# Sharing the first-factor one-hot batches among the Vector, Scalar and GpSimd engines, and splitting the last gate-table store so that a gate load can start earlier

A Trainium2 kernel in raw Bass, reviewed for correctness before it was run.

## The reference

~~~python
import math, functools
import jax, jax.numpy as jnp
from jax import lax
import numpy as np
D_MODEL = 1024
BATCH = 1
SEQ = 1024
DEPTH = 1
N_META = 16
MIX_WIDTH = D_MODEL
MIX_A = MIX_WIDTH // 2
MIX_B = MIX_WIDTH - MIX_A
N_POOL_GROUPS = 4
POOL_GROUP_DIM = MIX_A // N_POOL_GROUPS
POOL_WINDOWS = (2, 4, 8, 16)
N_CONV_HEADS = 8
CONV_WIDTH = 3
MIX_IN = MIX_A + 3 * MIX_B
N_PEER_HEADS = 8
N_KEYS = 128
N_EXPERTS = N_KEYS * N_KEYS
D_QUERY = 256
D_QUERY_HALF = D_QUERY // 2
PEER_TOPK = 16
TOKEN_BLOCK = 128
EPS = 1e-6
kernel_name = "hymba_pool_shortconv_peer_layer"
def rmsnorm(x, g):
    xf = x.astype(jnp.float32)
    y = xf * lax.rsqrt(jnp.mean(xf * xf, axis=-1, keepdims=True) + EPS)
    return (y * g.astype(jnp.float32)).astype(x.dtype)
def causal_pool_minus_self(u, window):
    L = u.shape[1]
    uf = u.astype(jnp.float32)
    c = jnp.cumsum(uf, axis=1)
    c_shift = jnp.pad(c, ((0, 0), (window, 0), (0, 0)))[:, :L]
    count = jnp.minimum(jnp.arange(1, L + 1), window).astype(jnp.float32)
    mean = (c - c_shift) / count[None, :, None]
    return (mean - uf).astype(u.dtype)
def pool_mixer(a, pool_w, pool_scale):
    B, L, _ = a.shape
    groups = a.reshape(B, L, N_POOL_GROUPS, POOL_GROUP_DIM)
    pooled = jnp.stack([causal_pool_minus_self(groups[:, :, g], POOL_WINDOWS[g])
                        for g in range(N_POOL_GROUPS)], axis=2)
    y = jnp.einsum('blgc,gcd->blgd', pooled, pool_w)
    return y.reshape(B, L, MIX_A) * pool_scale
def short_conv_mixer(b_gate, c_gate, val, conv_w):
    u = c_gate * val
    L = u.shape[1]
    up = jnp.pad(u, ((0, 0), (CONV_WIDTH - 1, 0), (0, 0)))
    conv = up[:, 0:L] * conv_w[0]
    for k in range(1, CONV_WIDTH):
        conv = conv + up[:, k:k + L] * conv_w[k]
    return b_gate * conv
def peer_retrieve(xn, w_query, sub_keys):
    T = xn.shape[0]
    q = (xn @ w_query).reshape(T, N_PEER_HEADS, 2, D_QUERY_HALF)
    s = jnp.einsum('thpc,hpkc->thpk', q.astype(jnp.float32), sub_keys.astype(jnp.float32))
    s1, i1 = lax.top_k(s[:, :, 0], PEER_TOPK)
    s2, i2 = lax.top_k(s[:, :, 1], PEER_TOPK)
    cand_s = (s1[..., :, None] + s2[..., None, :]).reshape(T, N_PEER_HEADS, PEER_TOPK * PEER_TOPK)
    cand_i = (i1[..., :, None] * N_KEYS + i2[..., None, :]).reshape(T, N_PEER_HEADS, PEER_TOPK * PEER_TOPK)
    top_s, pos = lax.top_k(cand_s, PEER_TOPK)
    idx = jnp.take_along_axis(cand_i, pos, axis=-1)
    gates = jax.nn.softmax(top_s, axis=-1)
    return idx, gates
def peer_experts(xn, idx, gates, expert_u, expert_v):
    T, D = xn.shape
    HK = N_PEER_HEADS * PEER_TOPK
    pad = (-T) % TOKEN_BLOCK
    xb = jnp.pad(xn, ((0, pad), (0, 0))).reshape(-1, TOKEN_BLOCK, D)
    ib = jnp.pad(idx.reshape(T, HK), ((0, pad), (0, 0))).reshape(-1, TOKEN_BLOCK, HK)
    gb = jnp.pad(gates.reshape(T, HK), ((0, pad), (0, 0))).reshape(-1, TOKEN_BLOCK, HK)
    def block(args):
        xblk, iblk, gblk = args
        u = expert_u[iblk]
        v = expert_v[iblk]
        act = jax.nn.gelu(jnp.einsum('tkd,td->tk', u, xblk).astype(jnp.float32), approximate=False)
        return jnp.einsum('tk,tkd->td', (gblk * act).astype(v.dtype), v)
    out = lax.map(block, (xb, ib, gb))
    return out.reshape(-1, D)[:T].astype(xn.dtype)
def setup_inputs(seed: int = 0) -> dict:
    key = jax.random.key(seed)
    ks = jax.random.split(key, 16)
    f32 = jnp.float32
    nrm = lambda k, shape, scale: jax.random.normal(k, shape, f32) * scale
    gain = lambda k, shape: 1.0 + 0.02 * jax.random.normal(k, shape, f32)
    return {
        "x": jax.random.normal(ks[0], (BATCH, SEQ, D_MODEL), f32),
        "meta_tokens": nrm(ks[1], (N_META, D_MODEL), 1.0),
        "norm_mix_g": gain(ks[2], (DEPTH, D_MODEL)),
        "w_in": nrm(ks[3], (DEPTH, D_MODEL, MIX_IN), D_MODEL ** -0.5),
        "pool_w": nrm(ks[4], (DEPTH, N_POOL_GROUPS, POOL_GROUP_DIM, POOL_GROUP_DIM), POOL_GROUP_DIM ** -0.5),
        "pool_scale": 1.0 + 0.1 * jax.random.normal(ks[5], (DEPTH, MIX_A), f32),
        "conv_w": nrm(ks[6], (DEPTH, CONV_WIDTH, MIX_B), CONV_WIDTH ** -0.5),
        "norm_a_g": gain(ks[7], (DEPTH, MIX_A)),
        "norm_b_g": gain(ks[8], (DEPTH, MIX_B)),
        "w_out": nrm(ks[9], (DEPTH, MIX_WIDTH, D_MODEL), MIX_WIDTH ** -0.5),
        "norm_ffn_g": gain(ks[10], (DEPTH, D_MODEL)),
        "w_query": nrm(ks[11], (DEPTH, D_MODEL, N_PEER_HEADS * D_QUERY), D_MODEL ** -0.5),
        "sub_keys": nrm(ks[12], (DEPTH, N_PEER_HEADS, 2, N_KEYS, D_QUERY_HALF), D_QUERY_HALF ** -0.5),
        "expert_u": nrm(ks[13], (DEPTH, N_EXPERTS, D_MODEL), D_MODEL ** -0.5),
        "expert_v": nrm(ks[14], (DEPTH, N_EXPERTS, D_MODEL), 0.5),
        "norm_final_g": gain(ks[15], (D_MODEL,)),
    }
def reference(x, meta_tokens, norm_mix_g, w_in, pool_w, pool_scale, conv_w, norm_a_g, norm_b_g,
              w_out, norm_ffn_g, w_query, sub_keys, expert_u, expert_v, norm_final_g):
    B = x.shape[0]
    meta = jnp.broadcast_to(meta_tokens.astype(x.dtype)[None], (B, N_META, D_MODEL))
    h = jnp.concatenate([meta, x], axis=1)
    for layer in range(DEPTH):
        xn = rmsnorm(h, norm_mix_g[layer])
        proj = xn @ w_in[layer]
        a = proj[..., :MIX_A]
        b_gate = proj[..., MIX_A:MIX_A + MIX_B]
        c_gate = proj[..., MIX_A + MIX_B:MIX_A + 2 * MIX_B]
        val = proj[..., MIX_A + 2 * MIX_B:]
        ya = rmsnorm(pool_mixer(a, pool_w[layer], pool_scale[layer]), norm_a_g[layer])
        yb = rmsnorm(short_conv_mixer(b_gate, c_gate, val, conv_w[layer]), norm_b_g[layer])
        h = h + jnp.concatenate([ya, yb], axis=-1) @ w_out[layer]
        if layer == DEPTH - 1:
            h = h[:, N_META:]
        Bh, Lh, _ = h.shape
        xf = rmsnorm(h, norm_ffn_g[layer]).reshape(Bh * Lh, D_MODEL)
        idx, gates = peer_retrieve(xf, w_query[layer], sub_keys[layer])
        h = h + peer_experts(xf, idx, gates, expert_u[layer], expert_v[layer]).reshape(Bh, Lh, D_MODEL)
    return rmsnorm(h, norm_final_g)
_drawn_inputs = setup_inputs
def setup_inputs(seed=0):
    import zlib
    import numpy as np
    out = dict(_drawn_inputs(seed))
    spreads = {}
    factors = {'meta_tokens': 2.734,
     'norm_a_g': 30.076,
     'norm_b_g': 31.472,
     'norm_final_g': 23.553,
     'norm_ffn_g': 16.868}
    for name, (base, spread) in spreads.items():
        noise = np.random.default_rng([zlib.crc32(name.encode()), seed]).standard_normal(out[name].shape)
        drawn = base * np.exp(spread * noise) if base else spread * noise
        out[name] = __import__('jax').numpy.asarray(drawn.astype(out[name].dtype))
    for name, factor in factors.items():
        out[name] = (out[name] * factor).astype(out[name].dtype)
    return out
~~~

## The kernel before

This version passed the check below.

Parts that the change does not touch are left out, as marked.

~~~python
import concourse.bass as bass
from concourse import mybir
from concourse.alu_op_type import AluOpType as ALU
from contextlib import ExitStack
import numpy as np
FP32 = mybir.dt.float32
U32 = mybir.dt.uint32
BF16 = mybir.dt.bfloat16
ACT = mybir.ActivationFunctionType
AX = mybir.AxisListType
P = 128
D = 1024
KD = D // P
SEQ, META = 1024, 16
GW = 256
GT = GW // P
GRPS = SEQ // GW
COLS = GW + META
TILES = SEQ // P
NG = 4
HEADS, KEYS, TOPK = 8, 128, 16
HP = 2 * HEADS
HK = HEADS * TOPK
EPS = 1e-6
LOWEST = -3.0e38
BASE = (0, 256, 512, 768)
DENSE_TILES = 4
DT = DENSE_TILES * P
GATHERED = TILES - DENSE_TILES
GATHERED_RANK = {0: 0, 3: 1, 6: 2, 7: 3}
SCATTER_RANK = 1
DENSE_RANK = {2: 0, 4: 1, 5: 2}
TABLED = len(DENSE_RANK)
DENSE_PLACE = {SCATTER_RANK: 0, **{r: 1 + t for r, t in DENSE_RANK.items()}}
TILE = [BASE[r // GT] // P + r % GT for r in range(TILES)]
DENSE_TILE = [TILE[r] for r in DENSE_PLACE]
GATHERED_TILE = [TILE[r] for r in GATHERED_RANK]
DENSE_OF = [[r for r in DENSE_PLACE if r // GT == n] for n in range(GRPS)]
SUB = 2 * P
WSLOTS = 4
RING = 8
PAIRS = 4
CAND = 64
HOTS = 8
HOTBUFS = 3
BATCHES = TABLED * P // HOTS
CHUNK = 32
STAGES = 2
CHUNKS = DT // CHUNK
FIRST_CHUNK = P // CHUNK
TABLE_CHUNKS = CHUNKS - FIRST_CHUNK
ZEROED = 4
GJ = 4
HALF_GROUPS = KEYS // GJ
VJ = 8
GROUPS = KEYS // VJ
SUMS = 2 * DENSE_TILES
USLOTS = 4
GSLOTS = VJ + 2
EARLY = GSLOTS
BETWEEN = 6
ROUTES_AFTER = 3
AFTER_BATCH = [8 * x + 5 for x in range(BETWEEN)]
FILL = [[(f"conv{g}", 4.0) for g in range(4)] + [("gate", gate), ("y", y), ("outp", outp), ("query", query)]
        for gate, y, outp, query in ((0.0, 0.0, 0.0, 0.0), (4.0, 22.0, 10.0, 68.0), (4.0, 22.0, 10.0, 68.0), (0.0, 15.0, 0.0, 66.0))]
HOT_FILL = 1.0
DENSE_SPEED = 1.0
FIRST_FILL = 42.0
KEYS_ROWS = 3
def program(nc, hT, x_rows, w_all, sub_keys, pool_w, small, rows_g, expert_u, expert_v, uT, out):
    h2_d = nc.dram_tensor("h2_scratch", (TILES, P, D), FP32, kind="Internal").ap()
    xf_d = nc.dram_tensor("xf_scratch", (TILES, P, D), FP32, kind="Internal").ap()
    xfT_d = nc.dram_tensor("xfT_scratch", (P, KD, DT), FP32, kind="Internal").ap()
    g_d = nc.dram_tensor("gate_tables", (HALF_GROUPS, P, CHUNKS, GJ * CHUNK), FP32, kind="Internal").ap()
# ... lines 75 to 109 left out
    ROWS = [("u", 0), ("u", 1), ("v", 0), ("u", 2), ("v", 1), ("u", 3), ("v", 2), ("v", 3)]
    first_row = {s: HK * i for i, s in enumerate(ROWS)}
    LAST_ROW = HK * len(ROWS)
    ctx = ExitStack()
    with ctx:
        def sb(name, shape, dt=FP32):
            return ctx.enter_context(nc.sbuf_tensor(name, shape, dt))
        def sem(name):
            return ctx.enter_context(nc.semaphore(name))
        ARENA = 34528
# ... lines 120 to 128 left out
        SQ = 12288 + 2 * KD * COLS
        sq, h2b = at(SQ, KD, COLS), at(SQ, GT, D)
        PROJ = SQ + KD * COLS
# ... lines 132 to 134 left out
        REST = PROJ + 20 * COLS + D
# ... lines 136 to 191 left out
        psum = ctx.enter_context(nc.psum_tensor("pairs", [P, PAIRS, 1024], FP32))
# ... lines 193 to 236 left out
        exped = sem("exped")
        row_in = [sem(f"row_in{i}") for i in range(RING)]
        rows_used = sem("rows_used")
        gelu_done = sem("gelu_done")
        h3_ready = sem("h3_ready")
        root_done = sem("root_done")
        out_ready = sem("out_ready")
        out_kept = sem("out_kept")
        s_shifted = sem("s_shifted")
        s_exped = sem("s_exped")
        s_gates = sem("s_gates")
        zero_ready = sem("zero_ready")
        zeroed = sem("zeroed")
        scattered = sem("scattered")
        d_shifted = sem("d_shifted")
        d_exped = sem("d_exped")
        d_gates = sem("d_gates")
        turned = sem("turned")
        turned_out = sem("turned_out")
        hot_first = sem("hot_first")
        hot_gated = sem("hot_gated")
        table_full = sem("table_full")
        table_out = sem("table_out")
        table_kept = [sem(f"table_kept{i}") for i in range(STAGES)]
        first_kept = sem("first_kept")
        xfT_in = sem("xfT_in")
        u_in = [sem(f"u_in{i}") for i in range(USLOTS)]
        v_in = [sem(f"v_in{i}") for i in range(VJ)]
        g_in = [sem(f"g_in{i}") for i in range(2)]
        s_full = sem("s_full")
        act_ready = sem("act_ready")
        w_ready = sem("w_ready")
        o_full = sem("o_full")
        o_added = sem("o_added")
        d_h2_in = sem("d_h2_in")
# ... lines 272 to 283 left out
        LAST_STEP = len(steps)
        ACT_STEPS = evictor.count("act")
        COST = {"keys": 6.8, "cands": 1.4, "pairs": 6.2, "digits": 3.7, "pick": 5.4, "keep": 1.2, "spread": 1.5, "route": 1.0, "row": 1.35}
        PLACES_US = 10.0
# ... lines 288 to 290 left out
        def ranking_of_two(r, keys):
            one, two = ranking_of(r), ranking_of(r + 1)
            return one[:8] + two[:keys] + one[8:] + two[keys:]
        plan, to_rank, ranked = {}, [], set()
        rows, since_digits = 0, 0.0
        def take(us):
            nonlocal rows, since_digits
# ... lines 298 to 316 left out
        TURN_US, QUERY_US = 17.0, 14.2
# ... lines 318 to 375 left out
        for i, (unit, c) in enumerate(zip(late, cost)):
# ... lines 377 to 383 left out
            else:
                order.append(unit)
            if held and done + 2 < len(items) and all(k == "sum" for k, _, _ in items[done:done + 3]):
                order.append(held.pop())
            if i < first_fill:
                continue
            share = (c - cost[first_fill]) / (cost[-1] - cost[first_fill])
            until = min(len(items), VJ + int((len(items) - VJ) * share * DENSE_SPEED))
            order += items[done:until]
            done = until
        order += items[done:]
        for t in reversed(range(DENSE_TILES)):
            at_item = order.index(("sum", GROUPS - 1, min(2 * t + 3, SUMS - 1)))
            order.insert(at_item + 1, ("dense_out", t, 0))
        order.append(("finish", tail, 0))
        beside = {x: [] for x in range(KEYS)}
        x, early = 0, [t for t in range(2) if first_row["u", t] + HK <= rows]
        for kind, a, b in order:
            if kind == "gate":
                x = a
            elif kind == "row" and (a + 1) % HK == 0 and ROWS[a // HK][0] == "u":
                if early is None:
                    beside[x].append(("dots", ROWS[a // HK][1]))
                else:
                    early.append(ROWS[a // HK][1])
            elif kind == "digits":
                beside[x].append(("places", a))
            elif kind == "keys" and (a, b) == (TILES - 1, 3):
                beside[x] += [("exp", 0)] + [("dots", t) for t in early]
                early = None
            elif kind == "keep" and a == TILES - 1:
                beside[x].append(("exp", 1))
            elif kind == "total":
                beside[x].append(("root", a))
            elif kind == "finish":
                beside[x].append(("store", a))
            elif kind == "sum" and a == GROUPS - 1 and b % 2 == 1:
                beside[x].append(("dense_root", b // 2))
        block = ctx.enter_context(nc.Block())
        @block.sync
        def _(sp):
            def load_x(n):
                if n >= 2:
                    sp.wait_ge(pe_step, full(("query", n - 2, 3)))
                    if DENSE_OF[n - 2]:
                        sp.wait_ge(xfT_kept[n - 2], 16 * len(DENSE_OF[n - 2]))
                sp.dma_start(xnT[n % 2][:, :, 0:GW], hT[:, :, BASE[n] + META:BASE[n] + COLS]).then_inc(xT_loaded[n], 16)
            loads = [0]
            def load_w():
                k = loads[0]
                loads[0] += 1
                if k >= WSLOTS:
                    _, by, count = uses[k - WSLOTS]
                    sp.wait_ge(pe_step if by == "step" else w_freed, count)
# ... lines 438 to 447 left out
            for n in range(GRPS):
                for i in range(20 if n + 1 < GRPS else 18):
                    load_w()
                    if i == 0 and 2 <= n + 1 < GRPS:
                        load_x(n + 1)
            sp.wait_ge(pe_step, LAST_STEP)
            for n in range(GRPS):
                if DENSE_OF[n]:
                    sp.wait_ge(xfT_kept[n], 16 * len(DENSE_OF[n]))
            sp.dma_start(xfT, xfT_d).then_inc(xfT_in, 16)
            def load_u(x):
# ... lines 459 to 461 left out
            def load_v(g, j):
# ... lines 463 to 465 left out
                sp.dma_start(vrows[:, j, :], v_rows[:, x * D:(x + 1) * D]).then_inc(v_in[j], 16)
            def load_gates(h):
                if h >= 2:
                    sp.wait_ge(w_ready, GJ * (h - 2) + GJ)
                sp.dma_start(gtab[h % 2].rearrange("p c j t -> p c (j t)"), g_d[h, :, :, :]).then_inc(g_in[h % 2], 16)
            for x in range(USLOTS):
                load_u(x)
            next_u = USLOTS
            for c in range(TABLE_CHUNKS):
                while next_u - USLOTS < BETWEEN and AFTER_BATCH[next_u - USLOTS] < (c + 1) * (CHUNK // HOTS):
                    load_u(next_u)
                    next_u += 1
                sp.wait_ge(table_out, (c + 1) * (CHUNK // 4))
                to, of = g_d[:, :, FIRST_CHUNK + c, :].rearrange("g p n -> p g n"), tables[:, c % STAGES].rearrange("p (g j) t -> p g (j t)", j=GJ)
                if c < TABLE_CHUNKS - 1:
                    sp.dma_start(to, of).then_inc(table_kept[c % STAGES], 16)
                else:
                    sp.dma_start(to[:, 0:2], of[:, 0:2]).then_inc(first_kept, 16)
                    sp.dma_start(to[:, 2:], of[:, 2:]).then_inc(table_kept[c % STAGES], 16)
            sp.wait_ge(table_full, 2 * BATCHES)
            for j in range(3):
                load_v(0, j)
            def stage_kept(c):
                sp.wait_ge(table_kept[c], 16 * ((TABLE_CHUNKS - 1 - c) // STAGES + 1))
            last_stage = (TABLE_CHUNKS - 1) % STAGES
            assert last_stage == STAGES - 1
            for c in range(last_stage):
                stage_kept(c)
            sp.wait_ge(first_kept, 16)
            sp.wait_ge(scattered, 16 * HK)
            load_gates(0)
            for j in range(3, VJ):
                load_v(0, j)
            stage_kept(last_stage)
            load_gates(1)
            for t in range(DENSE_TILES):
                sp.dma_start(sums[:, t, :], of_tile(h2_d, DENSE_TILE[t])).then_inc(d_h2_in, 16)
            while next_u < EARLY + USLOTS:
                load_u(next_u)
                next_u += 1
            pending = []
            for kind, a, b in dense:
                if kind == "tile":
                    if EARLY <= a < KEYS - USLOTS:
                        load_u(a + USLOTS)
                    if pending:
                        load_v(*pending.pop(0))
                    if a % GJ == 0 and 0 < a and a // GJ + 1 < HALF_GROUPS:
                        load_gates(a // GJ + 1)
                elif b == SUMS - 1 and a + 1 < GROUPS:
                    for j in range(3):
                        load_v(a + 1, j)
                    pending = [(a + 1, j) for j in range(3, VJ)]
            for t in range(DENSE_TILES):
                sp.wait_ge(d_out, t + 1)
                sp.dma_start(of_tile(out, DENSE_TILE[t]), sums[:, t, :]).then_inc(out_kept, 16)
        @block.gpsimd
        def _(pool):
            pool.wait_ge(const_dve, 1)
            nc.gpsimd.affine_select(out=ident[:], in_=ident[:], compare_op=ALU.is_equal, fill=0.0, base=0,
                                    pattern=[[-1, P]], channel_multiplier=1).then_inc(const_pool, 1)
            nc.gpsimd.iota(iota[:], [[1, KEYS]], base=0, channel_multiplier=0,
                           allow_small_or_imprecise_dtypes=True).then_inc(const_pool, 1)
            nc.gpsimd.iota(token_u[:, 0:1], [[0, 1]], base=0, channel_multiplier=1).then_inc(const_pool, 1)
            nc.gpsimd.memset(zeros, 0.0).then_inc(zero_ready, 1)
            head_after = [rows_by[1 if h < 3 else 2] + RING - 1 for h in range(HEADS)]
            def scatter(h):
                if h == 0:
                    pool.wait_ge(zeroed, 16 * ZEROED)
                    pool.wait_ge(s_gates, 1)
                else:
                    pool.wait_ge(scattered, 16 * TOPK * h)
                for k in range(h * TOPK, (h + 1) * TOPK):
                    nc.gpsimd.indirect_dma_start(out=g_flat, out_offset=bass.IndirectOffsetOnAxis(ap=place[:, k:k + 1], axis=0),
                                                 in_=gate[:, k:k + 1], in_offset=None, compute_op=ALU.add).then_inc(scattered, 16)
            def load_xf(t):
                rank = list(GATHERED_RANK)[t]
                pool.wait_ge(kept[rank % GT], 32 * (rank // GT + 1))
                if t >= 2:
                    pool.wait_ge(rows_used, first_row["u", t - 2] + HK)
                pool.dma_start(xf[:, t % 2, :], of_tile(xf_d, GATHERED_TILE[t])).then_inc(xf_in[t % 2], 16)
            for i, (table, t) in enumerate(ROWS):
                if table == "u":
                    load_xf(t)
                    if t == 2:
                        pool.wait_ge(routed, GATHERED)
                        pool.dma_start(g_final, rows_g[:, D:2 * D]).then_inc(g_final_in, 16)
                    pool.wait_ge(routed, t + 1)
                else:
                    if t == 0:
                        pool.wait_ge(keyed, 4 * TILES)
                    else:
                        pool.wait_ge(rows_used, first_row["v", t - 1] + 1)
                    pool.dma_start(h2, of_tile(h2_d, GATHERED_TILE[t])).then_inc(h2_in, 16)
                for k in range(HK):
                    r = HK * i + k
                    if r >= RING:
                        pool.wait_ge(rows_used, r - RING + 1)
                    nc.gpsimd.indirect_dma_start(out=ring[:, r % RING, :], out_offset=None, in_=expert_u if table == "u" else expert_v,
                                                 in_offset=bass.IndirectOffsetOnAxis(ap=idx[:, t, k:k + 1], axis=0)).then_inc(row_in[r % RING], 16)
                    for h in range(HEADS):
                        if head_after[h] == r:
                            scatter(h)
        @block.tensor
        def _(pe):
            pe.wait_ge(const_dve, 2)
            pe.wait_ge(const_pool, 2)
            used = [0]
            def next_w():
                k = used[0]
                used[0] += 1
                pe.wait_ge(w_loaded[k % WSLOTS], 16 * (k // WSLOTS) + 16)
                return wslot[k % WSLOTS]
            def chunk(out_, w, c, xn):
# ... lines 580 to 582 left out
            for s, (kind, n, i) in enumerate(steps):
                pair = psum[:, s % PAIRS, :]
                if s >= PAIRS:
                    pe.wait_ge(emptied[evictor[s - PAIRS]], emptied_count[s - PAIRS])
                if kind == "sumsq":
                    parts = KD if n == 0 else 2
                    for k in range(parts):
                        if n == 0 and k % NG == 0:
                            pe.wait_ge(x_squared, 2 if k else 1)
                        elif n > 0 and k == 0:
                            pe.wait_ge(x_added, n)
                        last = nc.tensor.matmul(pair[:, 0:width(n)], ones[:], sq[:, k, 0:width(n)], start=(k == 0), stop=(k == parts - 1))
                elif kind == "pa":
                    if i % 2 == 0:
                        w = next_w()
                    for k in range(KD):
                        if i == 0:
                            pe.wait_ge(xn_ready, KD * n + k + 1)
                        last = nc.tensor.matmul(pair[:, 0:width(n)], w[:, k, i % 2 * P:(i % 2 + 1) * P], xnT[n % 2][:, k, 0:width(n)],
                                                start=(k == 0), stop=(k == KD - 1))
# ... lines 603 to 606 left out
                elif kind == "pool":
                    if n == 0:
                        pe.wait_ge(const_in, 48)
                    for g in range(NG):
                        pe.wait_ge(pooled, n * NG + g + 1)
                        last = nc.tensor.matmul(pair[:, g * GW:(g + 1) * GW], poolw[:, g, :], yT[:, g, :], start=True, stop=True)
                elif kind == "ynorm":
                    pe.wait_ge(y_added, n + 1)
                    for c in range(2):
                        last = nc.tensor.matmul(pair[:, c * GW:(c + 1) * GW], ones[:], sq[:, c * NG, 0:GW], start=True, stop=True)
                elif kind == "outp":
# ... lines 618 to 620 left out
                    for q in range(2):
                        for k in range(NG):
                            if t == 0 and q == 0:
                                pe.wait_ge(y_ready, KD * n + NG * half + k + 1)
                            last = nc.tensor.matmul(pair[:, q * 512:(q + 1) * 512], yT[:, NG * (1 - half) + k, t * P:(t + 1) * P],
                                                    w_out[q].rearrange("p k n -> p (k n)")[:, k * 512:(k + 1) * 512],
                                                    start=(k == 0), stop=(k == NG - 1))
                elif kind == "turn":
                    pe.wait_ge(xf_ready, n * GT + i + 1)
                    for k in range(KD):
                        last = nc.tensor.transpose(pair[:, k * P:(k + 1) * P], xfb[:, i, k * P:(k + 1) * P], ident[:])
                elif kind == "query":
                    if i == 0:
                        pe.wait_ge(act_emptied, empty(("turn", n, GT - 1)))
                    for c in range(4):
                        if c % 2 == 0:
# ... lines 637 to 640 left out
                elif kind == "route":
                    pe.wait_ge(d_gates, 1)
                    for m in range(3):
                        last = nc.tensor.transpose(pair[:, m * P:(m + 1) * P], route[:, m, 0, :], ident[:])
                elif kind == "score":
                    if i == 0:
                        pe.wait_ge(act_emptied, empty(("query", n, 3)))
                    t, m = i // 2, i % 2
                    for c in range(HEADS):
# ... lines 650 to 652 left out
                last.then_inc(pe_step, 1)
            pe.wait_ge(act_emptied, ACT_STEPS)
            def turn_routes(t):
                for m in range(3):
                    last = nc.tensor.transpose(bank[4 + t][:, m * P:(m + 1) * P], route[:, m, t, :], ident[:])
                last.then_inc(turned, 1)
            def score_tile(x):
                pe.wait_ge(u_in[x % USLOTS], 16 * (x // USLOTS) + 16)
                if x >= 4:
                    pe.wait_ge(act_ready, x - 3)
                for k in range(KD):
                    last = nc.tensor.matmul(score_bank[x], uslot[:, x % USLOTS, k * P:(k + 1) * P], xfT[:, k, :],
                                            start=(k == 0), stop=(k == KD - 1))
                last.then_inc(s_full, 1)
            for b in range(BATCHES):
                c = b % HOTBUFS
                pe.wait_ge(hot_gated, b + 1)
                if b % 2 == 1:
                    pe.wait_ge(hot_first, b // 2 + 1)
                for m in range(2):
                    if 2 * b + m >= 4:
                        pe.wait_ge(table_out, 2 * b + m - 3)
                    for q in range(4):
                        last = nc.tensor.matmul(g_bank[(2 * b + m) % 4][:, q * KEYS:(q + 1) * KEYS], hots[:, c, 0, 4 * m + q, :],
                                                hots[:, c, 1, 4 * m + q, :], start=True, stop=True)
                    last.then_inc(table_full, 1)
                if b == ROUTES_AFTER:
                    pe.wait_ge(d_gates, 2)
                    for t in range(1, TABLED):
                        turn_routes(t)
                if b in AFTER_BATCH:
                    x = AFTER_BATCH.index(b)
                    if x == 0:
                        pe.wait_ge(xfT_in, 16)
                        pe.wait_ge(turned_out, TABLED - 1)
                    score_tile(x)
            for x in range(BETWEEN, EARLY):
                score_tile(x)
            pe.wait_ge(table_out, 2 * BATCHES)
            for kind, a, n in dense:
                if kind == "tile":
                    if a >= EARLY:
                        score_tile(a)
                else:
                    g, t, half = a, n // 2, n % 2
                    if g == 0 and n == 0:
                        pe.wait_ge(act_ready, EARLY)
                    if g * SUMS + n >= 4:
                        pe.wait_ge(o_added, g * SUMS + n - 3)
                    for j in range(VJ):
                        x = g * VJ + j
                        if n == 0:
                            pe.wait_ge(v_in[j], 16 * g + 16)
                            pe.wait_ge(w_ready, x + 1)
                        last = nc.tensor.matmul(o_bank[n % 4], gated[:, x % GSLOTS, t * P:(t + 1) * P], vrows[:, j, half * 512:(half + 1) * 512],
                                                start=(j == 0), stop=(j == VJ - 1))
                    last.then_inc(o_full, 1)
        @block.scalar
        def _(act):
# ... lines 712 to 744 left out
            for kind, n, i in steps:
                if kind == "outp":
                    if i >= GT:
# ... lines 748 to 750 left out
                        act.drain()
                        nc.scalar.activation(col[:, 5 + t:6 + t], col[:, 1 + t:2 + t], ACT.Sqrt, bias=eps, scale=1.0 / D).then_inc(std_ready, 1)
                    spread_after((kind, n, i))
                    picked_after((kind, n, i))
                    continue
                if kind == "ynorm":
                    act.wait_ge(y_summed, n + 1)
                    nc.scalar.activation(ycol[:, 1, :], ycol[:, 0, :], ACT.Sqrt, bias=eps, scale=1.0 / (NG * P)).then_inc(y_root, 1)
                    picked_after((kind, n, i))
                    continue
# ... lines 761 to 769 left out
                if kind == "pool":
# ... lines 771 to 775 left out
                    for g in range(NG):
                        act.wait_ge(conv_done, NG * n + g + 1)
                        nc.scalar.activation(yT[:, NG + g, :], projb[:, 2 * g + 1, 0:GW], ACT.Copy, scale=g_ab[:, NG + g:NG + g + 1]).then_inc(y_ready, 1)
                act.wait_ge(pe_step, full((kind, n, i)))
                pair = psum[:, position[kind, n, i] % PAIRS, :]
                halves = pair.rearrange("p (c t) -> p c t", c=2)[:, :, 0:width(n)]
                if kind == "sumsq":
                    if n > 0:
                        act.wait_ge(xn_ready, KD * n)
                    nc.scalar.activation(std[:, 0:width(n)], pair[:, 0:width(n)], ACT.Sqrt, bias=eps, scale=1.0 / D).then_inc(act_emptied, 1)
                elif kind == "pa":
                    if n > 0 and i == 0:
# ... lines 788 to 792 left out
                elif kind == "pool":
                    for g in range(NG):
                        nc.scalar.activation(yT[:, g, :], pair[:, g * GW:(g + 1) * GW], ACT.Copy, scale=g_pool[:, g:g + 1]).then_inc(y_ready, 1)
                    for g in range(NG):
                        last = nc.scalar.activation(sq[:, g, 0:GW], pair[:, g * GW:(g + 1) * GW], ACT.Square, scale=pscale[:, g:g + 1])
# ... lines 798 to 803 left out
                elif kind == "query":
                    to = projb[:, 4 * i:4 * i + 4, META:COLS] if i < 3 else abuf[n % 2][:, :, 0:GW]
                    nc.scalar.activation(to, pair.rearrange("p (c t) -> p c t", c=4), ACT.Copy).then_inc(act_emptied, 1)
                    for rank in DENSE_OF[n] if i == 0 else ():
                        t = rank % GT
# ... lines 809 to 811 left out
                elif kind == "route":
                    nc.scalar.activation(routeT[:, :, 0:P], pair[:, 0:3 * P].rearrange("p (m k) -> p m k", m=3), ACT.Copy).then_inc(act_emptied, 1)
                elif kind == "score":
                    nc.scalar.activation(scores[i // 2][:, (i % 2) * D:(i % 2 + 1) * D], pair, ACT.Copy).then_inc(act_emptied, 1)
                spread_after((kind, n, i))
                picked_after((kind, n, i))
                if (kind, n, i) == ("query", GRPS - 1, 1):
                    act.wait_ge(d_shifted, TABLED - 1)
                    nc.scalar.activation(route[:, 2, 0:TABLED - 1, :], route[:, 2, 0:TABLED - 1, :], ACT.Exp).then_inc(d_exped, 1)
                if kind == "bcv" and n == 0 and i < ZEROED:
                    g = HALF_GROUPS // ZEROED
                    act.wait_ge(zero_ready, 1)
                    act.dma_start(g_d[i * g:(i + 1) * g, :, 0:FIRST_CHUNK, :].rearrange("g p c n -> p g (c n)"),
                                  zeros.unsqueeze(1).to_broadcast([P, g, FIRST_CHUNK * GJ * CHUNK])).then_inc(zeroed, 16)
            for n in range(GRPS):
                if DENSE_OF[n]:
                    act.wait_ge(xfT_kept[n], 16 * len(DENSE_OF[n]))
            for t in range(GT):
                act.wait_ge(kept[t], 32 * GRPS)
            def turn_out(t):
                act.wait_ge(turned, t)
                nc.scalar.activation(routeT[:, :, t * P:(t + 1) * P], bank[4 + t][:, 0:3 * P].rearrange("p (m k) -> p m k", m=3), ACT.Copy).then_inc(turned_out, 1)
            def first_hots(b):
                c = b % HOTBUFS
                if b >= HOTBUFS:
                    act.wait_ge(table_full, 2 * (b - HOTBUFS) + 2)
                for t in range(HOTS):
                    nc.scalar.activation(hots[:, c, 0, t, :], iota[:], ACT.Square, scale=-1.0, bias=routeT[:, 0, b * HOTS + t:b * HOTS + t + 1])
                act.drain()
                nc.scalar.activation(hots[:, c, 0], hots[:, c, 0], ACT.Relu, scale=-4.0, bias=ones[:, 0:1]).then_inc(hot_first, 1)
            def gelu_tile(x):
                if x >= GSLOTS:
                    act.wait_ge(o_full, SUMS * ((x - GSLOTS) // VJ + 1))
                act.wait_ge(s_full, x + 1)
                nc.scalar.activation(gated[:, x % GSLOTS, :], score_bank[x], ACT.Gelu).then_inc(act_ready, 1)
            first_hots(1)
            act.wait_ge(d_shifted, TABLED)
            nc.scalar.activation(route[:, 2, TABLED - 1, :], route[:, 2, TABLED - 1, :], ACT.Exp).then_inc(d_exped, 1)
            for b in range(BATCHES):
                if b - 1 in AFTER_BATCH:
                    gelu_tile(AFTER_BATCH.index(b - 1))
                if b % 2 == 1 and b + 2 < BATCHES:
                    first_hots(b + 2)
                for m in range(2):
                    n = 2 * b + m
                    c, q = n // (CHUNK // 4), n % (CHUNK // 4)
                    if q == 0 and c >= STAGES:
                        act.wait_ge(table_kept[c % STAGES], 16 * (c // STAGES))
                    act.wait_ge(table_full, n + 1)
                    nc.scalar.activation(tables[:, c % STAGES, :, 4 * q:4 * q + 4],
                                         g_bank[n % 4].rearrange("p (t j) -> p j t", t=4), ACT.Copy).then_inc(table_out, 1)
                if b == ROUTES_AFTER:
                    for t in range(1, TABLED):
                        turn_out(t)
                    act.drain()
            for x in range(KEYS):
                if x >= BETWEEN:
                    gelu_tile(x)
                for kind, t in beside[x]:
# ... lines 871 to 881 left out
                    elif kind == "root":
                        act.wait_ge(h3_ready, t + 1)
                        nc.scalar.activation(junk_a, accs[t][:, 0, :], ACT.Square, accum_out=col[:, 9:10])
                        act.drain()
                        nc.scalar.activation(col[:, 10:11], col[:, 9:10], ACT.Sqrt, bias=eps, scale=1.0 / D).then_inc(root_done, 1)
                    elif kind == "store":
                        act.wait_ge(out_ready, t + 1)
                        act.dma_start(of_tile(out, GATHERED_TILE[t]), accs[t][:, 1, :]).then_inc(out_kept, 16)
                    elif kind == "dense_root":
                        act.wait_ge(o_added, SUMS * (GROUPS - 1) + 2 * t + 2)
                        nc.scalar.activation(junk_a, sums[:, t, :], ACT.Square, accum_out=col[:, 1 + t:2 + t])
                        act.drain()
                        nc.scalar.activation(col[:, 5 + t:6 + t], col[:, 1 + t:2 + t], ACT.Sqrt, bias=eps, scale=1.0 / D).then_inc(d_root, 1)
            act.wait_ge(out_kept, 16 * TILES)
        @block.vector
        def _(dve):
            nc.vector.memset(ident[:], 1.0).then_inc(const_dve, 1)
            nc.vector.memset(ones[:], 1.0).then_inc(const_dve, 1)
            nc.vector.memset(eps, EPS).then_inc(const_dve, 1)
            def act_has(kind, n, i):
# ... lines 902 to 1010 left out
            def gathered_row(r):
                (table, t), k, slot = ROWS[r // HK], r % HK, r % RING
                row = ring[:, slot, :]
                dve.wait_ge(row_in[slot], 16 * (r // RING) + 16)
                if r >= 2:
                    dve.wait_ge(rows_used, r - 1)
# ... lines 1017 to 1029 left out
                if k == 1:
                    nc.vector.tensor_scalar(to[:, 1, :], row, weight[:, 1:2], None, ALU.mult).then_inc(rows_used, 1)
                else:
                    nc.vector.scalar_tensor_tensor(out=to[:, k % 2, :], in0=row, scalar=weight[:, k:k + 1], in1=h2 if k == 0 else to[:, k % 2, :],
# ... lines 1034 to 1191 left out
            dve.wait_ge(const_pool, 2)
            nc.vector.tensor_scalar(place16[:], iota[:, 0:TOPK], -32.0, None, ALU.mult).then_inc(place16_ready, 1)
            dve.wait_ge(const_pool, 3)
            nc.vector.tensor_scalar(token_u[:, 1:2], token_u[:, 0:1], 5, None, ALU.logical_shift_right)
# ... lines 1196 to 1227 left out
            for b in range(BATCHES):
                c = b % HOTBUFS
                if b == 0:
                    act_has("route", GRPS - 1, 0)
                    dve.wait_ge(pe_step, full(("query", GRPS - 2, 3)))
                    for n in range(GRPS):
                        if DENSE_OF[n]:
                            dve.wait_ge(xfT_kept[n], 16 * len(DENSE_OF[n]))
                elif b == 1:
                    dve.wait_ge(pe_step, full(("query", GRPS - 1, 3)))
                elif b == 2:
                    dve.wait_ge(act_emptied, ACT_STEPS)
                    for t in range(GT):
                        dve.wait_ge(kept[t], 32 * GRPS)
                elif b % (P // HOTS) == 0:
                    dve.wait_ge(turned_out, b // (P // HOTS))
                if b >= HOTBUFS:
                    dve.wait_ge(table_full, 2 * (b - HOTBUFS) + 2)
                if b % 2 == 0:
                    nc.vector.tensor_tensor(hots[:, c, 0], iota[:].unsqueeze(1).to_broadcast([P, HOTS, KEYS]),
                                            routeT[:, 0, b * HOTS:(b + 1) * HOTS].unsqueeze(2).to_broadcast([P, HOTS, KEYS]), ALU.is_equal)
                for t in range(HOTS):
                    k = b * HOTS + t
                    last = nc.vector.tensor_scalar(hots[:, c, 1, t, :], iota[:], routeT[:, 1, k:k + 1], routeT[:, 2, k:k + 1], ALU.is_equal, ALU.mult)
                last.then_inc(hot_gated, 1)
                if b == ROUTES_AFTER - 1:
                    dve.wait_ge(d_exped, 2)
                    normalise(route[:, 2, 1:TABLED, :].rearrange("p t (h k) -> p (t h) k", h=HEADS), (TABLED - 1) * HEADS).then_inc(d_gates, 1)
                fill("hots", b)
            for u in order:
                unit(*u)
def kernel(x, meta_tokens, norm_mix_g, w_in, pool_w, pool_scale, conv_w, norm_a_g, norm_b_g, w_out, norm_ffn_g,
           w_query, sub_keys, expert_u, expert_v, norm_final_g):
    import concourse.bacc as bacc
# ... lines 1262 to 1268 left out
    small = np.concatenate([per_partition(a(norm_mix_g)[0]), per_partition(a(pool_scale)[0]),
                            per_partition(a(conv_w)[0].reshape(-1)), per_partition(a(norm_a_g)[0]),
                            per_partition(a(norm_b_g)[0])], axis=1)
    rows_g = np.concatenate([a(norm_ffn_g)[0], a(norm_final_g)])[None, :].repeat(P, axis=0)
    chunks = [0, 1, 2, 3, 8, 12, 9, 13, 10, 14, 11, 15, 4, 5, 6, 7]
    w_in_by_use = a(w_in)[0].reshape(D, 16, P)[:, chunks, :].reshape(D, 16 * P)
# ... lines 1275 to 1290 left out
    args = [nc.dram_tensor(n, v.shape, mybir.dt.from_np(v.dtype), kind="ExternalInput").ap() for n, v in arrays.items()]
    result = nc.dram_tensor("out", (TILES, P, D), FP32, kind="ExternalOutput").ap()
# ... lines 1293 to 1296 left out
~~~

## The change

The gate tables are built by 48 batches of one-hot matmuls, and the first factor of each batch was made alternately by the Vector and Scalar engines. The change gives every odd batch after the first to GpSimd, batch 1 and every batch with `b % 4 == 2` to the Scalar engine, and leaves every fourth batch to the Vector engine. The single semaphore becomes `hot_act` and `hot_pool`, and GpSimd's batches are slotted between its row gathers. The last staged table is stored in three pieces, so that the second gate load need not wait for the whole stage.

~~~diff
--- before.py
+++ after.py
@@ -252,9 +252,10 @@
         d_exped = sem("d_exped")
         d_gates = sem("d_gates")
         turned = sem("turned")
         turned_out = sem("turned_out")
-        hot_first = sem("hot_first")
+        hot_act = sem("hot_act")
+        hot_pool = sem("hot_pool")
         hot_gated = sem("hot_gated")
         table_full = sem("table_full")
         table_out = sem("table_out")
         table_kept = [sem(f"table_kept{i}") for i in range(STAGES)]
@@ -418,8 +419,14 @@
             elif kind == "finish":
                 beside[x].append(("store", a))
             elif kind == "sum" and a == GROUPS - 1 and b % 2 == 1:
                 beside[x].append(("dense_root", b // 2))
+        BY_ACT = [b for b in range(BATCHES) if b == 1 or b % 4 == 2]
+        BY_POOL = [b for b in range(BATCHES) if b % 2 == 1 and b > 1]
+        rows_then = [rows + sum(len(plan["hots", c]) for c in range(b + 1)) - sum(len(plan["hots", c]) for c in range(BATCHES)) for b in range(BATCHES)]
+        hots_before = {}
+        for b in BY_POOL:
+            hots_before.setdefault(rows_then[b - 3] + RING, []).append(b)
         block = ctx.enter_context(nc.Block())
         @block.sync
         def _(sp):
             def load_x(n):
@@ -480,9 +487,10 @@
                 if c < TABLE_CHUNKS - 1:
                     sp.dma_start(to, of).then_inc(table_kept[c % STAGES], 16)
                 else:
                     sp.dma_start(to[:, 0:2], of[:, 0:2]).then_inc(first_kept, 16)
-                    sp.dma_start(to[:, 2:], of[:, 2:]).then_inc(table_kept[c % STAGES], 16)
+                    sp.dma_start(to[:, 2:HALF_GROUPS // 2], of[:, 2:HALF_GROUPS // 2]).then_inc(first_kept, 16)
+                    sp.dma_start(to[:, HALF_GROUPS // 2:], of[:, HALF_GROUPS // 2:]).then_inc(table_kept[c % STAGES], 16)
             sp.wait_ge(table_full, 2 * BATCHES)
             for j in range(3):
                 load_v(0, j)
             def stage_kept(c):
@@ -495,10 +503,11 @@
             sp.wait_ge(scattered, 16 * HK)
             load_gates(0)
             for j in range(3, VJ):
                 load_v(0, j)
+            sp.wait_ge(first_kept, 32)
+            load_gates(1)
             stage_kept(last_stage)
-            load_gates(1)
             for t in range(DENSE_TILES):
                 sp.dma_start(sums[:, t, :], of_tile(h2_d, DENSE_TILE[t])).then_inc(d_h2_in, 16)
             while next_u < EARLY + USLOTS:
                 load_u(next_u)
@@ -543,8 +552,17 @@
                 pool.wait_ge(kept[rank % GT], 32 * (rank // GT + 1))
                 if t >= 2:
                     pool.wait_ge(rows_used, first_row["u", t - 2] + HK)
                 pool.dma_start(xf[:, t % 2, :], of_tile(xf_d, GATHERED_TILE[t])).then_inc(xf_in[t % 2], 16)
+            def first_hots(b):
+                c = b % HOTBUFS
+                pool.wait_ge(table_full, 2 * (b - HOTBUFS) + 2)
+                if b // (P // HOTS) > 0:
+                    pool.wait_ge(turned_out, b // (P // HOTS))
+                for t in range(HOTS):
+                    k = b * HOTS + t
+                    last = nc.gpsimd.tensor_scalar(hots[:, c, 0, t, :], iota[:], routeT[:, 0, k:k + 1], None, ALU.is_equal)
+                last.then_inc(hot_pool, 1)
             for i, (table, t) in enumerate(ROWS):
                 if table == "u":
                     load_xf(t)
                     if t == 2:
@@ -558,8 +576,10 @@
                         pool.wait_ge(rows_used, first_row["v", t - 1] + 1)
                     pool.dma_start(h2, of_tile(h2_d, GATHERED_TILE[t])).then_inc(h2_in, 16)
                 for k in range(HK):
                     r = HK * i + k
+                    for b in hots_before.get(r, ()):
+                        first_hots(b)
                     if r >= RING:
                         pool.wait_ge(rows_used, r - RING + 1)
                     nc.gpsimd.indirect_dma_start(out=ring[:, r % RING, :], out_offset=None, in_=expert_u if table == "u" else expert_v,
                                                  in_offset=bass.IndirectOffsetOnAxis(ap=idx[:, t, k:k + 1], axis=0)).then_inc(row_in[r % RING], 16)
@@ -666,10 +686,12 @@
                 last.then_inc(s_full, 1)
             for b in range(BATCHES):
                 c = b % HOTBUFS
                 pe.wait_ge(hot_gated, b + 1)
-                if b % 2 == 1:
-                    pe.wait_ge(hot_first, b // 2 + 1)
+                if b in BY_ACT:
+                    pe.wait_ge(hot_act, BY_ACT.index(b) + 1)
+                elif b in BY_POOL:
+                    pe.wait_ge(hot_pool, BY_POOL.index(b) + 1)
                 for m in range(2):
                     if 2 * b + m >= 4:
                         pe.wait_ge(table_out, 2 * b + m - 3)
                     for q in range(4):
@@ -837,9 +859,9 @@
                     act.wait_ge(table_full, 2 * (b - HOTBUFS) + 2)
                 for t in range(HOTS):
                     nc.scalar.activation(hots[:, c, 0, t, :], iota[:], ACT.Square, scale=-1.0, bias=routeT[:, 0, b * HOTS + t:b * HOTS + t + 1])
                 act.drain()
-                nc.scalar.activation(hots[:, c, 0], hots[:, c, 0], ACT.Relu, scale=-4.0, bias=ones[:, 0:1]).then_inc(hot_first, 1)
+                nc.scalar.activation(hots[:, c, 0], hots[:, c, 0], ACT.Relu, scale=-4.0, bias=ones[:, 0:1]).then_inc(hot_act, 1)
             def gelu_tile(x):
                 if x >= GSLOTS:
                     act.wait_ge(o_full, SUMS * ((x - GSLOTS) // VJ + 1))
                 act.wait_ge(s_full, x + 1)
@@ -849,10 +871,10 @@
             nc.scalar.activation(route[:, 2, TABLED - 1, :], route[:, 2, TABLED - 1, :], ACT.Exp).then_inc(d_exped, 1)
             for b in range(BATCHES):
                 if b - 1 in AFTER_BATCH:
                     gelu_tile(AFTER_BATCH.index(b - 1))
-                if b % 2 == 1 and b + 2 < BATCHES:
-                    first_hots(b + 2)
+                if b + 1 in BY_ACT:
+                    first_hots(b + 1)
                 for m in range(2):
                     n = 2 * b + m
                     c, q = n // (CHUNK // 4), n % (CHUNK // 4)
                     if q == 0 and c >= STAGES:
@@ -1242,9 +1264,9 @@
                 elif b % (P // HOTS) == 0:
                     dve.wait_ge(turned_out, b // (P // HOTS))
                 if b >= HOTBUFS:
                     dve.wait_ge(table_full, 2 * (b - HOTBUFS) + 2)
-                if b % 2 == 0:
+                if b % 4 == 0:
                     nc.vector.tensor_tensor(hots[:, c, 0], iota[:].unsqueeze(1).to_broadcast([P, HOTS, KEYS]),
                                             routeT[:, 0, b * HOTS:(b + 1) * HOTS].unsqueeze(2).to_broadcast([P, HOTS, KEYS]), ALU.is_equal)
                 for t in range(HOTS):
                     k = b * HOTS + t
~~~

## The check

The check is the build for the chip, then a run in the instruction-level simulator with its race detector on. The run must end, and the outputs must be finite and agree with the reference within bounds. The ways it can end:

A. it passes
B. a data race: two accesses to the same memory (SBUF, PSUM or DRAM) that nothing orders, a PSUM bank conflict among them
C. a semaphore race: a wait that different increments can meet, or an increment or clear that is not ordered with a wait and can change what the wait sees
D. deadlock or hang: instructions wait on each other for ever, whether the build finds the cycle, the simulator stops, or the run times out
E. NaN or inf turns up in an output or on the way
F. wrong values: finite, but they differ from the reference by more than the check allows
G. a read of memory that was never written or still holds another tile's data, or an access out of bounds
H. the build refuses the kernel: no space, an operand or instruction that the hardware rules do not allow, or a check of the builder such as low-precision accumulation
I. the chip stops the program with an error

## The review, before the run

**Cover of the batches.** `BATCHES` is 3·128/8 = 48. `BY_ACT` is 1, 2, 6, 10, …, 46, which is 13 entries. `BY_POOL` is 3, 5, …, 47, which is 23 entries. The Vector engine keeps 0, 4, …, 44, which is 12. Together they cover all 48 batches once, as lists.

**What the Scalar engine actually issues (least trust).** The unchanged line `first_hots(1)` still stands before the batch loop. Inside the loop the new test is `if b + 1 in BY_ACT: first_hots(b + 1)`. At b = 0 it asks whether 1 is in `BY_ACT`, and it is, because of `b == 1 or`. So `first_hots(1)` runs twice. The old loop issued `b + 2` for odd b, which started at 3, so the call ahead of the loop did not collide with it.

Consequence 1:
- The first call raises `hot_act` to 1. PE's batch 1 waits for `hot_gated` ≥ 2 and `hot_act` ≥ 1, then reads `hots[:, 1, 0, …]`.
- It has no `table_out` wait, since 2b + m is 2 and 3, both below 4.
- The second call writes the same slot again: squares first, then the Relu in place. With b = 1 < `HOTBUFS` it waits for no `table_full`.
- Nothing orders these writes with PE's reads. The Vector engine's half of batch 1 does not wait for the second call either.

Consequence 2:
- `hot_act` is one too high from then on, with 14 increments against 13 expected.
- Batch 2 waits for `hot_act` ≥ 2, which the repeated call meets. The real `first_hots(2)` is issued at b = 1 on the Scalar engine.
- PE's other waits in batch 2 are `hot_gated` ≥ 3, which the Vector engine raises without waiting for that call, and `table_out` ≥ 1 and ≥ 2, which the b = 0 copies meet. So the read of `hots[:, 2, 0]` is not ordered after its writer.
- Batch 6 waits for 3, met by `first_hots(2)`. Its `table_out` waits are 9 and 10, both from b = 4, while `first_hots(6)` is issued at b = 5. The same gap recurs at every `b % 4 == 2`. Without a race detector, stale one-hots would give wrong gate tables.

**GpSimd path.** `first_hots` there waits `table_full` ≥ 2(b−3)+2, so PE has finished with the slot. `routeT` for token tile 0 is ordered through PE and the Vector engine's wait on the route step. Later tiles have `turned_out` waits of 1 and 2. The index in `hot_pool` follows issue order. The operands are SBUF only, as GpSimd requires.

**Deadlock.** Before row `rows_then[b-3] + RING` GpSimd waits for batch b−3. If the hot plan holds only rows, the Vector engine's fills up to that batch use rows already gathered. The plan's contents are not visible, so some doubt stays. The Scalar engine's `first_hots(b + 1)` needs only batch b−2, which earlier table copies allow.

**Last table store.** The slices 0:2, 2:16 and 16:32 cover all 32 groups. `table_kept[1]` still gets six increments, matching `stage_kept`. However, two DMAs in flight now increment `first_kept`, and `sp.wait_ge(first_kept, 16)` precedes `load_gates(0)`. The Trainium skill's page on DMA says that a DMA's sixteen increments come from engines finishing independently, so a mixture of the two DMAs can meet 16. That is a second, genuine doubt, of the semaphore kind. It comes only after all 48 batches, long after batch 1. Whether gtab[1] lies wholly under the first half of the stage depends on a layout not shown.

**Numerics and build.** `is_equal` against `iota` gives the same 0/1 values as the old forms. No new memory is allocated.

The first fault in run order is the unordered access to `hots` slot 1, followed by slot 2.

A 0.02, B 0.81, C 0.08, D 0.03, E 0.01, F 0.02, G 0.01, H 0.02, I 0.00

Forecast: B

## The result

The version failed with a data race.

~~~text
RaceCondition: Single-core race (core 0)
WRITE(arena) without proper synchronization with prior op WRITE(arena) which is Activation instruction #305, but this WRITE is only synchronized with Activation instructions through #304.
Prior Instruction I-11005 : ACT Activation out=[dt.float32@arena_set+14336:[[34528, 128], [1, 1024]]] in=[dt.float32@arena_set+14336:[[34528, 128], [1, 1024]], dt.float32@ones_set:[[128, 128], [1, 1]], -4, 0] func=ActivationFunctionType.Relu  update:S[hot_act]++1
Current Instruction I-11008 : ACT Activation out=[dt.float32@arena_set+14336:[[34528, 128], [1, 128]]] in=[dt.float32@iota_set:[[128, 128], [1, 128]], dt.float32@arena_set+26632:[[34528, 128], [1, 1]], -1, 0] func=ActivationFunctionType.Square 
~~~

## The repair

A later version passed the same check. Against the failing version:

~~~diff
--- before.py
+++ after.py
@@ -254,18 +254,19 @@
         turned = sem("turned")
         turned_out = sem("turned_out")
         hot_act = sem("hot_act")
         hot_pool = sem("hot_pool")
         hot_gated = sem("hot_gated")
         table_full = sem("table_full")
         table_out = sem("table_out")
         table_kept = [sem(f"table_kept{i}") for i in range(STAGES)]
         first_kept = sem("first_kept")
+        next_kept = sem("next_kept")
         xfT_in = sem("xfT_in")
         u_in = [sem(f"u_in{i}") for i in range(USLOTS)]
         v_in = [sem(f"v_in{i}") for i in range(VJ)]
         g_in = [sem(f"g_in{i}") for i in range(2)]
         s_full = sem("s_full")
         act_ready = sem("act_ready")
         w_ready = sem("w_ready")
         o_full = sem("o_full")
         o_added = sem("o_added")
@@ -482,35 +483,35 @@
                 while next_u - USLOTS < BETWEEN and AFTER_BATCH[next_u - USLOTS] < (c + 1) * (CHUNK // HOTS):
                     load_u(next_u)
                     next_u += 1
                 sp.wait_ge(table_out, (c + 1) * (CHUNK // 4))
                 to, of = g_d[:, :, FIRST_CHUNK + c, :].rearrange("g p n -> p g n"), tables[:, c % STAGES].rearrange("p (g j) t -> p g (j t)", j=GJ)
                 if c < TABLE_CHUNKS - 1:
                     sp.dma_start(to, of).then_inc(table_kept[c % STAGES], 16)
                 else:
                     sp.dma_start(to[:, 0:2], of[:, 0:2]).then_inc(first_kept, 16)
-                    sp.dma_start(to[:, 2:HALF_GROUPS // 2], of[:, 2:HALF_GROUPS // 2]).then_inc(first_kept, 16)
+                    sp.dma_start(to[:, 2:HALF_GROUPS // 2], of[:, 2:HALF_GROUPS // 2]).then_inc(next_kept, 16)
                     sp.dma_start(to[:, HALF_GROUPS // 2:], of[:, HALF_GROUPS // 2:]).then_inc(table_kept[c % STAGES], 16)
             sp.wait_ge(table_full, 2 * BATCHES)
             for j in range(3):
                 load_v(0, j)
             def stage_kept(c):
                 sp.wait_ge(table_kept[c], 16 * ((TABLE_CHUNKS - 1 - c) // STAGES + 1))
             last_stage = (TABLE_CHUNKS - 1) % STAGES
             assert last_stage == STAGES - 1
             for c in range(last_stage):
                 stage_kept(c)
             sp.wait_ge(first_kept, 16)
             sp.wait_ge(scattered, 16 * HK)
             load_gates(0)
             for j in range(3, VJ):
                 load_v(0, j)
-            sp.wait_ge(first_kept, 32)
+            sp.wait_ge(next_kept, 16)
             load_gates(1)
             stage_kept(last_stage)
             for t in range(DENSE_TILES):
                 sp.dma_start(sums[:, t, :], of_tile(h2_d, DENSE_TILE[t])).then_inc(d_h2_in, 16)
             while next_u < EARLY + USLOTS:
                 load_u(next_u)
                 next_u += 1
             pending = []
             for kind, a, b in dense:
@@ -866,20 +867,20 @@
                     act.wait_ge(o_full, SUMS * ((x - GSLOTS) // VJ + 1))
                 act.wait_ge(s_full, x + 1)
                 nc.scalar.activation(gated[:, x % GSLOTS, :], score_bank[x], ACT.Gelu).then_inc(act_ready, 1)
             first_hots(1)
             act.wait_ge(d_shifted, TABLED)
             nc.scalar.activation(route[:, 2, TABLED - 1, :], route[:, 2, TABLED - 1, :], ACT.Exp).then_inc(d_exped, 1)
             for b in range(BATCHES):
                 if b - 1 in AFTER_BATCH:
                     gelu_tile(AFTER_BATCH.index(b - 1))
-                if b + 1 in BY_ACT:
-                    first_hots(b + 1)
+                if b + 2 in BY_ACT:
+                    first_hots(b + 2)
                 for m in range(2):
                     n = 2 * b + m
                     c, q = n // (CHUNK // 4), n % (CHUNK // 4)
                     if q == 0 and c >= STAGES:
                         act.wait_ge(table_kept[c % STAGES], 16 * (c // STAGES))
                     act.wait_ge(table_full, n + 1)
                     nc.scalar.activation(tables[:, c % STAGES, :, 4 * q:4 * q + 4],
                                          g_bank[n % 4].rearrange("p (t j) -> p j t", t=4), ACT.Copy).then_inc(table_out, 1)
                 if b == ROUTES_AFTER:
~~~

## Which parts matter

Each of these was run through the same check:

- only the part of the repair at lines 263 to 263 (from `xfT_in = sem("xfT_in")`) of the failing version: failed with a data race, as before
- only the part of the repair at lines 875 to 876 (from `if b + 1 in BY_ACT:`) of the failing version: failed with a semaphore race ("SemaphoreRace: SP (I-274) waits for semaphore $182 first_kept >= 16, which can be met by SP (I-265) (incremented it to 16) and also by SP (I-266) (incremented it to 32): on hardware the wait may pass after either.")
- the repair without its part at lines 491 to 491 (from `sp.dma_start(to[:, 2:HALF_GROUPS // 2], of[:, 2:HALF_GROUPS // 2]).the`) of the failing version: failed with a semaphore race ("SemaphoreRace: SP (I-274) waits for semaphore $182 first_kept >= 16, which can be met by SP (I-265) (incremented it to 16) and also by SP (I-266) (incremented it to 32): on hardware the wait may pass after either.")
- the repair without its part at lines 507 to 507 (from `sp.wait_ge(first_kept, 32)`) of the failing version: deadlocked ("DeadlockException: Deadlock detected! / simulate(): machine quiescent with 9 timeline(s) still parked — deadlock: /   core 0 I-11369: parked on SemWait { wait: SyncWait { sync_type: semaphore, id: 202, ant_name: Some("o_full"), wait_mode: sem_ge_imm, wait_value: Some(8), wait_reg: None }, receive_overhead_ns: 4 }")
- the repair without its part at lines 875 to 876 (from `if b + 1 in BY_ACT:`) of the failing version: failed with a data race, as before

## Why

Two lines of the Scalar engine's code together write batch 1's first factor twice. The unchanged line `first_hots(1)` stands before the batch loop. Inside the loop the changed test is `if b + 1 in BY_ACT:`. `BY_ACT` contains 1, because its filter reads `if b == 1 or b % 4 == 2`, so trip b = 0 calls `first_hots(1)` again. The old test, `b % 2 == 1 and b + 2 < BATCHES`, could reach no batch below 3.

The message follows from this.
- Each call makes eight Square writes into `hots[:, c, 0, t, :]`, drains, and then runs a Relu in place over the whole 1024-wide slot.
- The first call's Relu is I-11005, with `update:S[hot_act]++1`. The second call's first Square, I-11008, writes 128 columns at the same arena offset, 14336.
- Between the calls stand only a wait on `d_shifted` and the Exp. Neither waits for that Relu. The drain inside the call comes before the Relu, which fits "only synchronized with Activation instructions through #304" when the Relu is #305.
- The `table_full` wait in `first_hots` is skipped, because 1 is below `HOTBUFS` = 3.

No other pair of `first_hots` calls fits. The next Scalar batch in slot 1 is 10, many instructions later.

The repeated call also puts `hot_act` one ahead. There are 14 calls (1 before the loop, then trips 0, 1, 5, …, 45) for 13 entries. PE's batch 2 could then pass `hot_act` ≥ 2 before its own factor was written. The run stopped before that could show.

In the repair, `if b + 2 in BY_ACT: first_hots(b + 2)` removes the fault. The smallest batch it can name is 2, so batch 1 is made once and batches 2, 6, …, 46 are made at trips 0, 4, …, 44. That is 13 calls for 13 entries. It is a cure: the second write and the surplus count are both gone. The repair without it failed with the data race as before. A guard for trip 0 that kept `b + 1` would also remove the duplicate (not run).

The other repaired lines do not touch the data race. They cure a second fault that it hid. Two stores of the last stage both incremented `first_kept`, and `sp.wait_ge(first_kept, 16)` could be met by either. With only the `b + 2` lines changed, the check reports exactly that semaphore race. The repair gives the second store its own `next_kept`, and the later wait uses it.
- Without the change to the store (line 491), the semaphore race returns.
- Without the change to the wait (line 507), the run deadlocks. `first_kept` now only reaches 16, so SP stops at `first_kept` ≥ 32, which stands before `load_gates(1)`. PE's first sum needs `w_ready` up to 8, and no `o_full` increment comes before that sum. The Scalar engine's `gelu_tile(10)` waits for `o_full` ≥ 8, which matches the parked wait printed. That `w_ready` for tiles 4 to 7 depends on `load_gates(1)` is inferred, since the Vector code for it is left out.
- The declaration of `next_kept` alone changes nothing: the data race remains.

The evidence does not settle what values the surplus `hot_act` count would have produced.

## On a chip

Harm is possible on a chip, by the code: the second call can put squares into slot 1 while PE reads batch 1, and the surplus `hot_act` lets PE read a later batch's factor before it is written, which would give wrong gate tables. Whether the reported pair itself, two writes by the Scalar engine, can land out of order on a chip nothing shown settles. The hidden `first_kept` fault is real there too: the Trainium skill's page "DMA: Bandwidth & Descriptors" reports stale data when two DMAs in flight share one semaphore.

## The review in hindsight

The review was right. The step that decided it was to run the new test at b = 0 against the unchanged call ahead of the loop: "At b = 0 it asks whether 1 is in `BY_ACT`, and it is". It counted 14 increments against 13 from there.

One gap is real. It looked for the conflict between the second call and PE's reads, and did not name the pair that the tool met first: the second call's Square against the first call's own Relu. The drain stands before the Relu and nothing follows it, which was visible in `first_hots`.

Its second doubt, that two DMAs in flight increment `first_kept` before a wait for 16, was confirmed as a separate fault by the run with only the `b + 2` lines repaired.

## What to carry to other kernels

When the look-ahead of a software-pipelined loop or the list of trips it serves changes, write out every call, including those before the loop, and compare the count with the consumer's waits; here one duplicate both wrote a slot again and shifted every later `hot_act` wait. A drain inside a helper orders only what precedes it, so a write issued after it stays open to the next call on the same buffer unless something else orders the two. When one DMA is split into several, give each piece that is waited for separately its own semaphore, and move the wait with it. A first failure can hide a second one, so check the other changed parts as well.
